# A change to a kernel

A Trainium2 kernel in raw Bass. Each change is traced through the code before it is run; then its result is given, and at the end why.

## The inputs

From the reference program:

~~~python
D_MODEL = 1024
BATCH = 1
SEQ = 256
DEPTH = 2
N_META = 16
Q_BLOCK = 128
EPS = 1e-6
SSM_WIDTH = 256
SSM_GROUP = 16
SSM_GROUPS = SSM_WIDTH // SSM_GROUP
SSM_STATE = 64
DIFF_HEADS = 4
DIFF_QK_DIM = 64
DIFF_V_DIM = 2 * DIFF_QK_DIM
DIFF_WIDTH = DIFF_HEADS * DIFF_V_DIM
FOX_HEADS = 4
FOX_HEAD_DIM = 64
FOX_WIDTH = FOX_HEADS * FOX_HEAD_DIM
MIX_WIDTH = SSM_WIDTH + DIFF_WIDTH + FOX_WIDTH
IN_SPLIT = (SSM_WIDTH, DIFF_WIDTH, DIFF_WIDTH, DIFF_WIDTH,
            FOX_WIDTH, FOX_WIDTH, FOX_WIDTH, FOX_HEADS)
IN_WIDTH = SSM_WIDTH + 3 * DIFF_WIDTH + 3 * FOX_WIDTH + FOX_HEADS
D_FF_DENSE = 2816
N_EXPERTS = 8
TOP_K = 2
D_FF_EXPERT = 3584
N_DENSE = (DEPTH + 1) // 2
N_MOE = DEPTH // 2
kernel_name = "hymba_s5_diffattn_fox_moe_trunk"
~~~

The reference program's inputs, by name, type and shape:

~~~text
x: float32 [1, 256, 1024]
meta_tokens: float32 [16, 1024]
norm_mix_g: float32 [2, 1024]
w_in: float32 [2, 1024, 2564]
w_out: float32 [2, 1024, 1024]
ssm_lambda_re: float32 [2, 16, 64]
ssm_lambda_im: float32 [2, 16, 64]
ssm_log_dt: float32 [2, 16]
ssm_b_re: float32 [2, 16, 64, 16]
ssm_b_im: float32 [2, 16, 64, 16]
ssm_c_re: float32 [2, 16, 16, 64]
ssm_c_im: float32 [2, 16, 16, 64]
ssm_d: float32 [2, 16, 16]
ssm_w_glu: float32 [2, 256, 512]
diff_lambda_q1: float32 [2, 64]
diff_lambda_k1: float32 [2, 64]
diff_lambda_q2: float32 [2, 64]
diff_lambda_k2: float32 [2, 64]
diff_subln_g: float32 [2, 128]
fox_forget_b: float32 [2, 4]
norm_ffn_g: float32 [2, 1024]
dense_w1: float32 [1, 1024, 2816]
dense_w3: float32 [1, 1024, 2816]
dense_w2: float32 [1, 2816, 1024]
moe_router: float32 [1, 1024, 8]
moe_w1: float32 [1, 8, 1024, 3584]
moe_w3: float32 [1, 8, 1024, 3584]
moe_w2: float32 [1, 8, 3584, 1024]
final_norm_g: float32 [1024]
~~~

## The kernel

This version passes the check below. Parts that the changes do not touch are left out, as marked.

~~~python
import math
import concourse.bass as bass
from concourse import mybir
from contextlib import ExitStack
F32 = mybir.dt.float32
I32 = mybir.dt.int32
F32R = mybir.dt.float32r
ALU = mybir.AluOpType
ACT = mybir.ActivationFunctionType
AX = mybir.AxisListType
P = 128
DEPTH = 2
D = 1024
KD = D // P
N_META, SEQ = 16, 256
L = N_META + SEQ
TT = [(0, 128), (128, 128), (256, 16)]
# ... lines 18 to 23 left out
FF = 2816
NFF = FF // P
# ... lines 26 to 29 left out
MAGIC = 12582912.0
LN2_HI, LN2_LO = 0.693359375, -2.12194440e-4
SIN_2PI = 6.2831850
NEG = -1.0e30
SLOT = 4096
# ... lines 35 to 40 stand in the diff
def heads_last(u):
    return UNITS[u][2] == 1
def head_unit(kind, h):
    return UNITS.index((kind, h, 1))
def build(nc, a, out):
    ctx = ExitStack()
    with ctx:
        ctx.enter_context(nc.allow_non_contiguous_dma(reason="small parameter loads"))
        def sb(name, cols, dt=F32):
            return ctx.enter_context(nc.sbuf_tensor(name, [P, cols], dt))
        ring_at = -(-nc.sbuf_base // 32) * 32
        ring = sb("weight_ring", RING * SLOT)
        late = sb("late_region", 2 * SLOT)
        res_at = ring_at + 4 * (RING + 2) * SLOT
        region = {n: sb(n, KD * L) for n in ("resT", "mixedT", "hT", "cosT", "sinT", "foxqk")}
        attn = sb("attn_temps", 2720)
        bank = [ctx.enter_context(nc.psum_tensor(f"bank{i}", [P, 512], F32)) for i in range(8)]
        def cut(tensor, start, *dims):
            n = math.prod(dims)
            v = tensor[:, start:start + n]
            if len(dims) == 2:
                v = v.rearrange("p (a b) -> p a b", b=dims[1])
            if len(dims) == 3:
                v = v.rearrange("p (a b c) -> p a b c", b=dims[1], c=dims[2])
            return v
        resT, hT, mixedT = (cut(region[n], 0, KD, L) for n in ("resT", "hT", "mixedT"))
        cosT, sinT = (cut(region[n], 0, NST, L) for n in ("cosT", "sinT"))
        fqa, fka = cut(region["foxqk"], 0, FH, L), cut(region["foxqk"], FH * L, FH, L)
        sqT = mixedT
        dqT, dkT = cut(late, 0, DH, L), cut(late, 1088, DH, L)
        uT = cut(late, 2176, 2, L)
        vtok = cut(late, 2720, 3, 768)
# ... lines 73 to 80 stand in the diff
        a_buf = cut(attn, 2176, 2, L)
        aT_tail = cut(late, 7744, 2, 3, 64)
        aT = cut(late, 5024, 2, 2, 2 * P)
        o_buf_t, sq_o_t, rs_t = sb("o_buf", 2 * L), sb("o_square", 2 * L), sb("rstd", L)
        rs0_t = sb("rstd_first", L)
        o_buf, sq_o = cut(o_buf_t, 0, 2, L), cut(sq_o_t, 0, 2, L)
        fgz, fgm, fgc = (cut(attn, i * L, L) for i in range(3))
        ys, yq, ye, gy = (cut(region["cosT"], i * 544, 2, L) for i in range(4))
        glu_e = cut(region["sinT"], 0, 2, L)
        racc = cut(region["foxqk"], 0, RT, D)
        mhT = cut(region["hT"], 0, KD, SEQ)
        htok = cut(region["cosT"], 0, RT, D)
        g_ffn_b, g_fin_b = cut(region["sinT"], 0, D), cut(region["sinT"], D, D)
        ysb = cut(region["hT"], 0, D)
        def split_pair(name, at, *dims):
            n = math.prod(dims)
            pair = []
            for i, part in enumerate(("hi", "lo")):
# ... lines 99 to 104 stand in the diff
        e1, g_e = cut(attn, 0, 2, 512), cut(region["hT"], 1024, 2, 512)
        sel, selg, scat = cut(attn, 1024, RT, P), cut(attn, 1280, RT, P), cut(attn, 1536, SEQ)
        const_t = sb("constants", 6 * P + 2 * L + 9)
        ident, avgD, avgV, onesF, tri, slot_iota = (cut(const_t, i * P, P) for i in range(6))
        time_iota, ones_row = cut(const_t, 6 * P, L), cut(const_t, 6 * P + L, L)
# ... lines 110 to 127 left out
        router_t = sb("router", KD * NE)
        router = cut(router_t, 0, KD, NE)
# ... lines 130 to 133 left out
        events = {}
        def ev(name):
            if name not in events:
                events[name] = ctx.enter_context(nc.semaphore(name))
# ... lines 138 to 143 stand in the diff
        mchunk_used = ctx.enter_context(nc.semaphore("expert_chunk_used"))
        groups = {}
        def open_group(pe, name):
            n = len(groups)
            groups[name] = (n % 6, n // 6)
            if n >= 6:
                pe.wait_ge(bank_free[n % 6], n // 6)
            return bank[n % 6]
        def close_group(ins, name):
            ins.then_inc(bank_full[groups[name][0]], 1)
        def take(eng, name):
            b, use = groups[name]
            eng.wait_ge(bank_full[b], use + 1)
            return bank[b]
        def release(ins, name):
            ins.then_inc(bank_free[groups[name][0]], 1)
        def evacuated(eng, name):
            b, use = groups[name]
            eng.wait_ge(bank_free[b], use + 1)
        class Chain:
            def __init__(self, eng, sem):
                self.eng, self.sem, self.base, self.n = eng, sem, 0, 0
            def __call__(self, ins):
# ... lines 167 to 175 stand in the diff
            for name, lo, hi in (("u", 0, 256), ("fvg", 2304, 2564), ("dq", 256, 768), ("dk", 768, 1280),
                                 ("dv", 1280, 1792), ("fqk", 1792, 2304)):
                chunk(f"{name}{l}", w_in[:, :, lo:hi], KD, hi - lo)
# ... lines 179 to 200 stand in the diff
        order += [(NFB - 1, "w2")]
        NC = 2 * len(order)
        assert NC % MRING == 0 and NC % SPLITS == 0
        def mslot(c):
            return ring[:, (c % MRING) * HALF:(c % MRING) * HALF + HALF]
        def expert_chunk(e, c):
            (fb, kind), half = order[c // 2], c % 2
            if kind == "w2":
                lo = 512 * fb + 256 * half
                src = a["moe_w2"][0, e, lo:lo + 256, :].rearrange("(k p) n -> p k n", p=P)
                return src, mslot(c).rearrange("p (k n) -> p k n", n=D)
            src = a[f"moe_{kind}"][0, e, 512 * half:512 * half + 512, 512 * fb:512 * fb + 512]
            return src.rearrange("(k p) n -> p k n", p=P), mslot(c).rearrange("p (k n) -> p k n", n=512)
        def last_chunk(fb, kind):
            return 2 * order.index((fb, kind)) + 1
        silu_after = {last_chunk(fb, "w1"): fb for fb in range(NFB)}
        gate_after = {last_chunk(fb, "w3"): fb for fb in range(NFB)}
        turn_after = {last_chunk(fb + 1, "w1"): fb for fb in range(NFB - 1)}
        FIRST_DOWN = last_chunk(0, "w2") - 1
        SCATTER_AFTER = last_chunk(3, "w3") + 1
# ... lines 221 to 223 left out
        SSM_AT = [{5: 0, 7: 1, 8: 2, 10: 3, 11: 4}, {0: 0, 1: 1, 3: 2, 4: 3, 6: 4, 7: 5, 9: 6, 10: 7}]
        def phase_tile(engine, step, i, tmp):
            step(engine.tensor_scalar(sinT[:, i, :], time_iota, sm(192)[:, i:i + 1], None, ALU.mult))
            step(engine.tensor_scalar(cosT[:, i, :], sinT[:, i, :], 0.25, None, ALU.add))
# ... lines 228 to 233 stand in the diff
            def mm(o, lhsT, rhs, start, stop):
                return nc.tensor.matmul(o, lhsT, rhs, start=start, stop=stop)
            def done_with_chunk(ins):
                ins.then_inc(chunk_used, 1)
            def transposed_params():
                pe.wait_ge(ev("identity_ready"), 2)
                pe.wait_ge(ev("params_loaded"), 16 * N_PARAM)
                b = open_group(pe, "prm")
                close_group(nc.tensor.transpose(b[:, 0:70], rows_t[0:70, :], ident[0:70, 0:70]), "prm")
                pe.wait_ge(ev("dt_wide_ready"), 1)
                b = open_group(pe, "ldt")
                close_group(nc.tensor.transpose(b[:, 0:16], dt_wide[0:16, :], ident[0:16, 0:16]), "ldt")
            def ssm_weights(l):
                pe.wait_ge(ev(f"b_blocks{l}"), 1)
                b = open_group(pe, f"bT{l}")
# ... lines 249 to 252 left out
                close_group(ins, f"bT{l}")
                pe.wait_ge(ev(f"c_blocks{l}"), 1)
                b = open_group(pe, f"cT{l}")
                for i in range(4):
                    ins = nc.tensor.transpose(b[:, i * P:(i + 1) * P], c_exp[:, i, :], ident)
                close_group(ins, f"cT{l}")
            def feature_norm(n):
                b = open_group(pe, f"ssq{n}")
                for k in range(KD):
# ... lines 262 to 264 left out
                    if k == KD // 2:
                        pe.wait_ge(ev(f"squares_dve{n}"), 1)
                    ins = mm(b[:, 0:L], avgD, sqT[:, k, :], k == 0, k == KD - 1)
                close_group(ins, f"ssq{n}")
            def project(n, name, w, lo, m, rhs_ready):
                b = open_group(pe, name)
                for k in range(KD):
                    if rhs_ready:
                        pe.wait_ge(ev(f"h{n}"), k + 1)
                    ins = mm(b[0:m, 0:L], w[:, k, lo:lo + m], hT[:, k, :], k == 0, k == KD - 1)
                close_group(ins, name)
                return ins
            def ssm_in(l, i):
                r = i % 4
                if i == 0:
                    evacuated(pe, f"bT{l}")
                    evacuated(pe, f"z{l}u1")
                for c in range(2):
                    name = f"bu{l}{i}{c}"
                    b = open_group(pe, name)
# ... lines 285 to 295 left out
            def mixer_inputs(l, n):
                steps = []
                def feature(cname, key, cols, last):
                    def f(key=key, cols=cols, last=last):
                        w = chunk_ready(pe, f"{cname}{l}")
                        ins = project(n, f"z{l}{key}", w, cols[0], cols[1], False)
                        if last:
                            pe.wait_ge(bank_full[groups[f"z{l}{key}"][0]], groups[f"z{l}{key}"][1] + 1)
                            pe.sem_inc(chunk_used, 1)
                    steps.append(f)
                def tokens(cname, key, cols, t, last):
                    def f():
# ... lines 308 to 314 left out
                        if last:
                            pe.wait_ge(bank_full[groups[name][0]], groups[name][1] + 1)
                            pe.sem_inc(chunk_used, 1)
# ... lines 318 to 322 left out
                pe.wait_ge(bank_full[groups[name][0]], groups[name][1] + 1)
                pe.sem_inc(chunk_used, 1)
# ... lines 325 to 347 left out
            def scores(l, u):
                kind, h, t = UNITS[u]
# ... lines 350 to 378 left out
            def values(l, u):
                kind, h, _ = UNITS[u]
# ... lines 381 to 428 left out
            def mix_ready(l, k):
                if k == 0:
                    pe.wait_ge(ev(f"ssm_out{l}"), 2)
                elif k == 2:
                    pe.wait_ge(ev(f"diff_out{l}"), DH)
                elif k == 6:
                    for h in range(FH):
                        evacuated(pe, f"o{l}_{head_unit('f', h)}")
            def output_projection_features(l):
                for half in range(2):
                    w = chunk_ready(pe, f"out{l}{half}")
                    for m in range(4):
                        name = f"r{l}{4 * half + m}"
                        b = open_group(pe, name)
                        for k in range(KD):
                            if half == 0 and m == 0:
                                mix_ready(l, k)
                            ins = mm(b[:, 0:L], w[:, k, P * m:P * m + P], mixedT[:, k, :], k == 0, k == KD - 1)
                        close_group(ins, name)
                    pe.wait_ge(bank_full[groups[name][0]], groups[name][1] + 1)
                    pe.sem_inc(chunk_used, 1)
            def output_projection_tokens(l):
                for half in range(2):
                    w = chunk_ready(pe, f"out{l}{half}")
                    for t in range(RT):
                        tok = slice(N_META + P * t, N_META + P * t + P)
                        name = f"rt{t}{half}"
                        b = open_group(pe, name)
                        for k in range(KD):
                            if half == 0 and t == 0:
                                mix_ready(l, k)
                            mm(b[:, :], mixedT[:, k, tok], w[:, k, :], k == 0, False)
                        for j in range(4):
                            ins = mm(b[:, P * j:P * j + P], resT[:, 4 * half + j, tok], ident, False, j == 3)
# ... lines 463 to 495 stand in the diff
                b = open_group(pe, f"xT{k}")
                for t, (q0, qn) in enumerate(TT):
                    ins = nc.tensor.transpose(b[:, q0:q0 + qn], xtok[0:qn, t, P * k:P * k + P], ident[0:qn, 0:qn])
                close_group(ins, f"xT{k}")
            for l in range(DEPTH):
# ... lines 501 to 504 left out
                if l == 0:
                    output_projection_features(l)
                    feature_norm(1)
                    dense()
            output_projection_tokens(1)
            for j in range(4):
                b = open_group(pe, f"mh{j}")
# ... lines 512 to 517 left out
                close_group(ins, f"mh{j}")
            for t in range(RT):
                b = open_group(pe, f"lg{t}")
                for k in range(KD):
                    if t == 0 and k % 2 == 0:
                        evacuated(pe, f"mh{k // 2}")
                    ins = mm(b[:, 0:NE], mhT[:, k, P * t:P * t + P], router[:, k, :], k == 0, k == KD - 1)
                close_group(ins, f"lg{t}")
            chosen = sm(48, 16)
            pe.wait_ge(ev("chosen"), 1)
            for name, mats in (("rank0", [(tri, 0)]), ("rank1", [(onesF, 0), (tri, 1)]),
                               ("count", [(onesF, 0), (onesF, 1)])):
                b = open_group(pe, name)
                for i, (m, t) in enumerate(mats):
                    ins = mm(b[:, 0:NE], m, chosen[:, NE * t:NE * t + NE], i == 0, i == len(mats) - 1)
                close_group(ins, name)
            n_groups = len(groups)
# ... lines 535 to 537 left out
            def gather(n):
                pe.wait_ge(ev("sel_ready"), n + 1)
                for d in range(KD):
                    b = bank[2 + d // 4]
                    for t in range(RT):
                        ins = mm(b[:, P * (d % 4):P * (d % 4) + P], htok[:, t, P * d:P * d + P], sel[:, t, :],
# ... lines 544 to 561 left out
            def turn(j, fb):
                pe.wait_ge(ev("g_ready"), 7 * j + fb + 1)
                for i in range(4):
                    ins = nc.tensor.transpose(bank[4][:, P * i:P * i + P], g_e[:, fb % 2, P * i:P * i + P], ident)
                ins.then_inc(ev("turned"), 1)
            def down(j, fb):
                pe.wait_ge(ev("turn_split"), 7 * j + fb + 1)
                for half in range(2):
                    c = 2 * order.index((fb, "w2")) + half
                    pe.wait_ge(ev("split_lo"), NC * j + c + 1)
                    for i in range(2):
                        f = slice(P * (2 * half + i), P * (2 * half + i) + P)
                        for col in range(2):
                            w = slice(D * i + 512 * col, D * i + 512 * col + 512)
                            ins = three(bank[6 + col][:, :], gT_hi[:, fb % 2, f], gT_lo[:, fb % 2, f],
                                        w_hi[:, c % SPLITS, w], w_lo[:, c % SPLITS, w],
                                        fb == 0 and half == 0 and i == 0, fb == 6 and half == 1 and i == 1)
                    ins.then_inc(mchunk_used, 1)
            def scatter(n):
                pe.wait_ge(ev("scat_evac"), n + 1)
                pe.wait_ge(ev("y_evac"), 2 * n + 2)
                for i in range(4):
                    t, half = i // 2, i % 2
                    mm(bank[2 + i][:, :], scat[:, P * t:P * t + P], ysb[:, 512 * half:512 * half + 512],
# ... lines 586 to 589 left out
            with pe.Fori(0, n_jobs) as j:
                pe.wait_ge(ev("gather_split"), j + 1)
                for fb in range(NFB):
                    if fb == 1:
                        pe.wait_ge(ev("added"), 4 * j + 4)
                    up(j, fb, "w1")
# ... lines 596 to 599 left out
                    up(j, fb, "w3")
                    if fb == 3:
                        pe.wait_ge(ev("selg_ready"), j + 1)
                        for t in range(RT):
                            ins = nc.tensor.transpose(bank[5][:, P * t:P * t + P], selg[:, t, :], ident)
                        ins.then_inc(ev("scat_turned"), 1)
                    if fb:
                        down(j, fb - 1)
                turn(j, NFB - 1)
                gather(j + 1)
                down(j, NFB - 1)
            scatter(n_jobs)
# ... lines 612 to 627 stand in the diff
                    ee = e if c + MRING < NC else e + 1
                    sp.wait_ge(ev("split_lo"), NC * e + c + 1)
                    if (c + MRING) % NC == FIRST_DOWN:
                        sp.sem_inc(ev("down_claimed"), 1)
                    load(ee, (c + MRING) % NC)
            for c in range(MRING, NC):
                sp.wait_ge(ev("split_lo"), NC * (NE - 1) + c - MRING + 1)
                load(NE - 1, c)
            sp.wait_ge(ev("jobs_ready"), 1)
            n_jobs = sp.value_load(ints[0:1, 3:4], min_val=NE, max_val=MAX_JOBS)
            with sp.If(n_jobs > NE):
                with sp.Fori(NE, n_jobs) as j:
                    e = sp.value_load(ints[0:1, bass.ds(j - NE, 1)], min_val=0, max_val=NE - 1)
                    for c in range(NC):
                        sp.wait_ge(ev("split_lo"), NC * j + c - MRING + 1)
                        if c in (0, 2, FIRST_DOWN):
                            sp.sem_inc(ev("down_claimed"), 1)
                        load(e, c)
            sp.wait_ge(ev("out_ready"), 2)
            for t in range(RT):
                sp.dma_start(out[0, P * t:P * t + P, :], racc[:, t, :]).then_inc(ev("out_stored"), 16)
            sp.wait_ge(ev("out_stored"), 16 * RT)
        @block.gpsimd
        def _(pool):
# ... lines 652 to 668 left out
            setup(g.memset(avgD, 1.0 / D))
# ... lines 670 to 686 left out
            for l in range(DEPTH):
# ... lines 688 to 691 left out
                pool.sem_inc(ev(f"phases{l}"), 1)
                step = Chain(pool, ev(f"pool_steps{l}"))
                for i in range(NST):
# ... lines 695 to 698 left out
                    w0, w1 = w_scan[:, i % 2, 0, :], w_scan[:, i % 2, 1, :]
# ... lines 700 to 709 left out
            for c in range(SPLITS):
                pool.wait_ge(mslot_full[c], 16 * (NC // MRING) * n_jobs)
                pool.sem_inc(mslot_full[c], 16)
        @block.scalar
        def _(act):
# ... lines 715 to 720 left out
            def param(dst, src):
                act.dma_start(dst, src).then_inc(ev("params_loaded"), 16)
# ... lines 723 to 745 left out
            def squares(n, count):
                act.wait_ge(ev(f"res{n}"), 4)
                if n:
                    act.wait_ge(ev(f"res{n}"), count)
                nc.scalar.activation(sqT[:, 0:4, :], resT[:, 0:4, :], ACT.Square).then_inc(ev(f"squares_act{n}"), 1)
            def copy(dst, src):
                return nc.scalar.activation(dst, src, ACT.Copy)
# ... lines 753 to 785 left out
            def mixer_evac(l):
                def tokens(key, cols, t):
                    b = take(act, f"z{l}{key}{t}")
                    qn, at = TT[t][1], 512 if key == "fv" else 0
# ... lines 790 to 803 left out
                def fox(i):
                    act.wait_ge(ev("fox_select"), 2)
                    b = take(act, f"z{l}fqk{i}")
                    dst, h = (fqa, fka)[i // 2], 2 * (i % 2)
# ... lines 808 to 826 left out
            def glu(l):
                for m in range(2):
                    b = take(act, f"glu{l}{2 + m}")
                    release(nc.scalar.activation(glu_e[:, m, :], b[:, 0:L], ACT.Exp, scale=-1.0), f"glu{l}{2 + m}")
            def exps(l, u):
                kind, h, t = UNITS[u]
                kmax = sum(TT[t])
                act.wait_ge(ev(f"scores{l}"), u + 1)
                for m in range(2 if kind == "d" else 1):
                    at = 321 + 4 * (u % 3) + m
                    nc.scalar.activation(e_buf[u % 3][:, m, 0:kmax], s_buf[u % 3][:, m, 0:kmax], ACT.Exp,
                                         bias=small[:, at:at + 1], accum_out=small[:, at + 2:at + 3]
                                         ).then_inc(ev(f"exps{l}{kind}"), 1)
            def probs_evac(l, u):
                kind, h, t = UNITS[u]
                name = f"at{l}_{u}"
                b = take(act, name)
                tiles = b[:, 0:3 * P].rearrange("p (k q) -> p k q", q=P)
                if h is None:
                    dst = aT_tail[:, "df".index(kind), :, :].rearrange("p k (h q) -> p k h q", q=16)
                    src = b[:, 0:3 * P].rearrange("p (k h q) -> p k h q", h=4, q=TAIL)[:, :, :, TAIL - 16:TAIL]
                    for kt, (_, kn) in enumerate(TT):
                        ins = copy(dst[0:kn, kt, :, :], src[0:kn, kt, :, :])
                else:
                    ins = copy(aT[:, h % 2, 0:t + 1, P * t:P * t + P], tiles[:, 0:t + 1, :])
                release(ins, name)
            def head_out(l, u):
                kind, h, _ = UNITS[u]
                name = f"o{l}_{u}"
                b = take(act, name)
                if kind == "f":
                    release(copy(mixedT[64 * (h % 2):64 * (h % 2) + 64, 6 + h // 2, :], b[0:64, 0:L]), name)
# ... lines 859 to 861 left out
                release(copy(o_buf[:, h % 2, :], b[:, 0:L]), name)
                evacuated(act, name)
                nc.scalar.activation(sq_o[:, h % 2, :], o_buf[:, h % 2, :], ACT.Square).then_inc(ev(f"o_square{l}"), 1)
            def attention(l, evacuations):
# ... lines 866 to 868 left out
                for u in range(len(UNITS) + 2):
# ... lines 870 to 874 left out
                        head_out(l, u - 1)
                    if u >= 2 and heads_last(u - 2) and UNITS[u - 2][0] == "d":
                        head_rstd(l, u - 2)
                    if u < len(UNITS):
# ... lines 879 to 884 stand in the diff
            act.wait_ge(ev("lam_dots"), 4)
            nc.scalar.activation(sm(32, 4), sm(36, 4), ACT.Exp).then_inc(ev("lam_exp"), 1)
            params_turned()
            for l in range(DEPTH):
# ... lines 889 to 901 stand in the diff
                    norm_rstd(2)
            for half in range(2):
                for t in range(RT):
                    b = take(act, f"rt{t}{half}")
                    release(copy(racc[:, t, 512 * half:512 * half + 512], b[:, :]), f"rt{t}{half}")
# ... lines 907 to 909 left out
            evacuated(act, "rt01")
            evacuated(act, "rt11")
# ... lines 912 to 915 left out
            for j in range(4):
                b = take(act, f"mh{j}")
                release(copy(mhT[:, 2 * j:2 * j + 2, :], b[:, :].rearrange("p (k t) -> p k t", k=2)), f"mh{j}")
            act.wait_ge(ev("margin"), 1)
            nc.scalar.activation(sm(104, 2), sm(106, 2), ACT.Exp).then_inc(ev("margin_exp"), 1)
            def split_hi(j, m):
                act.wait_ge(mslot_full[m % MRING], 16 * ((NC // MRING) * j + m // MRING + 1))
                copy(w_hi[:, m % SPLITS, :], mslot(m)).then_inc(ev("split_hi"), 1)
            def gather_hi():
                for b in range(2):
                    copy(h_hi[:, 4 * b:4 * b + 4, :], bank[2 + b][:, :].rearrange("p (k s) -> p k s", k=4)
                         ).then_inc(ev("gather_hi"), 1)
            def turn_hi(j, fb):
                act.wait_ge(ev("turned"), 7 * j + fb + 1)
                copy(gT_hi[:, fb % 2, :], bank[4][:, :]).then_inc(ev("turn_hi"), 1)
            act.wait_ge(chunk_used, len(chunks))
            for m in range(SPLITS):
# ... lines 933 to 937 left out
            with act.Fori(0, n_jobs) as j:
                for c in range(NC):
# ... lines 940 to 942 left out
                    if c == NC - 1:
                        copy(ysb[:, 0:512], bank[6][:, :]).then_inc(ev("y_evac"), 1)
                    if c in silu_after:
                        fb = silu_after[c]
                        nc.scalar.activation(e1[:, fb % 2, :], bank[2 * (fb % 2)][:, :], ACT.Silu
                                             ).then_inc(ev("silu_done"), 1)
                    split_hi(j, c + SPLITS)
                    if c in turn_after:
                        turn_hi(j, turn_after[c])
                    if c == SCATTER_AFTER:
                        act.wait_ge(ev("scat_turned"), j + 1)
                        copy(scat, bank[5][:, 0:SEQ]).then_inc(ev("scat_evac"), 1)
# ... lines 955 to 963 left out
        def _(dve):
            v = nc.vector
            step = Chain(dve, ev("dve_steps"))
            for k in range(KD):
# ... lines 968 to 970 left out
                dve.sem_inc(ev("res0"), 1)
# ... lines 972 to 979 left out
            def normalise(n):
                l, kind = n // 2, n % 2
# ... lines 982 to 993 left out
            def discretise(l):
# ... lines 995 to 1019 left out
                dve.sem_inc(ev(f"angles{l}"), 1)
                for i in range(NST // 2):
                    phase_tile(v, step, i, rs_t[:, :] if l else t_dve)
                dve.sem_inc(ev(f"phases{l}"), 1)
            def coefficients(l):
# ... lines 1025 to 1050 left out
                dve.sem_inc(ev(f"b_blocks{l}"), 1)
# ... lines 1052 to 1054 left out
                dve.sem_inc(ev(f"c_blocks{l}"), 1)
            def ssm_scan(l, i):
# ... lines 1057 to 1061 left out
                w0, w1 = w_scan[:, i % 2, 0, :], w_scan[:, i % 2, 1, :]
# ... lines 1063 to 1072 left out
                v.tensor_tensor_scan(w1, m, w1, 0.0, ALU.mult, ALU.add).then_inc(ev(f"w_ready{l}"), 1)
# ... lines 1074 to 1100 left out
            def glu(l):
# ... lines 1102 to 1105 left out
                for m in range(2):
# ... lines 1107 to 1109 left out
                    dve.sem_inc(ev(f"ssm_out{l}"), 1)
            def unit_scores(l, u):
                kind, h, t = UNITS[u]
                kmax = sum(TT[t])
                maps = 2 if kind == "d" else 1
                for m in range(maps):
                    name = f"s{l}_{u}_{m}"
                    b = take(dve, name)
                    release(v.scalar_tensor_tensor(s_buf[u % 3][:, m, 0:kmax], b[:, 0:kmax], SCALE,
                                                   mask[:, t, 0:kmax], ALU.mult, ALU.add), name)
                    evacuated(dve, name)
                at = 321 + 4 * (u % 3)
                v.tensor_reduce(small[:, at:at + maps], s_buf[u % 3][:, 0:maps, 0:kmax], AX.X, ALU.max,
                                negate=True).then_inc(ev(f"scores{l}"), 1)
            def unit_probs(l, u):
                kind, h, t = UNITS[u]
                kmax = sum(TT[t])
                maps = 2 if kind == "d" else 1
                done = 2 * (u + 1) if kind == "d" else u + 1 - KIND_UNITS
                dve.wait_ge(ev(f"exps{l}{kind}"), done)
                if u >= 2:
                    take(dve, f"at{l}_{u - 2}")
                at = 321 + 4 * (u % 3) + 2
                su = small[:, at:at + 2]
                step(v.reciprocal(su[:, 0:maps], su[:, 0:maps]))
                o, e = a_buf[:, u % 2, 0:kmax], e_buf[u % 3][:, :, 0:kmax]
                if kind == "d":
# ... lines 1137 to 1142 left out
            def head_norm(l, h):
                b = take(dve, f"hn{l}_{h}")
                dve.wait_ge(ev(f"head_rstd_first{l}"), h + 1)
                rsqrt(b[:, 0:L], f"hn{l}_{h}")
                v.scalar_tensor_tensor(mixedT[:, 2 + h, :], o_buf[:, h % 2, :], sm(46 + l, 1), rs_t[:, :],
                                       ALU.mult, ALU.mult).then_inc(ev(f"diff_out{l}"), 1)
                dve.wait_ge(ev(f"diff_out{l}"), h + 1)
            def attention(l):
# ... lines 1151 to 1153 left out
                for u in range(len(UNITS) + 2):
# ... lines 1155 to 1157 left out
                        unit_probs(l, u)
                    if u >= 2 and heads_last(u - 2) and UNITS[u - 2][0] == "d":
                        head_norm(l, UNITS[u - 2][1])
                    if u == 1:
# ... lines 1162 to 1180 stand in the diff
            for g in range(2):
                ins = v.tensor_copy(dt_wide[0:16, 64 * g:64 * g + 64], dt_rows[0:16, g:g + 1].to_broadcast([16, 64]))
            ins.then_inc(ev("dt_wide_ready"), 1)
            dve.wait_ge(ev("lam_loaded"), 16 * 4)
# ... lines 1185 to 1193 left out
            evacuated(dve, "prm")
            normalise(0)
            dve.wait_ge(ev("h0"), KD)
            dve.wait_ge(ev("lam_exp"), 1)
            step(v.tensor_tensor(sm(44, 2), sm(34, 2), sm(32, 2), ALU.subtract))
# ... lines 1199 to 1201 left out
            evacuated(dve, "ldt")
# ... lines 1203 to 1207 left out
            for l in range(DEPTH):
                if l == 0:
                    forget_gate(l)
                for i in range(NST):
                    ssm_scan(l, i)
                    if l == 1 and i == 2:
                        forget_gate(l)
# ... lines 1215 to 1227 stand in the diff
            def token_rstd(step, event):
                dve.wait_ge(ev(event), 1)
                step(v.tensor_scalar(sm(116, 2), sm(100, 2), 1.0 / D, EPS, ALU.mult, ALU.add))
                step(v.tensor_tensor(sm(116, 2), sm(116, 2), sm(114, 2), ALU.mult))
# ... lines 1232 to 1245 left out
            for t in range(RT):
                b = take(dve, f"lg{t}")
                release(v.tensor_copy(lg[:, NE * t:NE * t + NE], b[:, 0:NE]), f"lg{t}")
                evacuated(dve, f"lg{t}")
            def first_largest(best, pick):
                step(v.tensor_reduce(best, two(lg), AX.X, ALU.max))
                step(v.tensor_tensor(two(eq), two(lg), best.unsqueeze(2).to_broadcast([P, RT, NE]), ALU.is_equal))
                for t in range(RT):
                    w = slice(NE * t, NE * t + NE)
# ... lines 1255 to 1259 left out
            v.tensor_tensor(sm(106, 2), m2, m1, ALU.subtract).then_inc(ev("margin"), 1)
# ... lines 1261 to 1266 left out
            for t in range(RT):
                w = slice(NE * t, NE * t + NE)
                step(v.tensor_scalar(gate[:, w], sel1[:, w], g1[:, t:t + 1], None, ALU.mult))
                step(v.scalar_tensor_tensor(gate[:, w], sel2[:, w], g2[:, t:t + 1], gate[:, w], ALU.mult, ALU.add))
            for t in range(RT):
                w = slice(NE * t, NE * t + NE)
                b = take(dve, f"rank{t}")
                release(v.scalar_tensor_tensor(pos[:, w], b[:, 0:NE], 1.0, chosen[:, w], ALU.add, ALU.mult), f"rank{t}")
                evacuated(dve, f"rank{t}")
# ... lines 1276 to 1284 left out
            release(v.tensor_scalar(full, b[:, 0:NE], float(P), None, ALU.is_gt), "count")
# ... lines 1286 to 1326 left out
            def add_scattered(n):
                for i in range(4):
                    r = racc[:, i // 2, 512 * (i % 2):512 * (i % 2) + 512]
                    dve.wait_ge(ev("scattered"), 4 * n + i + 1)
                    v.tensor_tensor(r, r, bank[2 + i][:, :], ALU.add).then_inc(ev("added"), 1)
# ... lines 1332 to 1336 left out
            first = moe_step.n
# ... lines 1338 to 1340 left out
            with dve.Fori(0, n_jobs) as j:
                moe_step.base, moe_step.n = STEPS * j + first, 0
                for c in range(NC):
                    if c == GATHER_AFTER:
                        turn_lo(j, NFB - 1)
                    if c == NC - 1:
                        dve.wait_ge(mchunk_used, NC * j + NC)
                        v.tensor_copy(ysb[:, 512:D], bank[7][:, :]).then_inc(ev("y_evac"), 1)
# ... lines 1349 to 1374 left out
            dve.sem_inc(ev("final_ready"), 1)
# ... lines 1376 to 1398 left out
~~~

## The check

Each version is built for the chip and then run in the instruction-level simulator with its race detector on. The run must end, and the outputs must be finite and agree with the reference within bounds. A version can fail by a data race, a semaphore race, a deadlock, NaN or inf, wrong values, a read of memory that it has not written, or a refusal by the build. The simulator fills memory that was never written with NaN and refuses most reads of bytes that still belong to an earlier tile.

## Change 1, to the kernel above

~~~diff
--- before.py
+++ after.py
@@ -35,6 +35,8 @@
 RING = 5
 HALF = SLOT // 2
 MRING, SPLITS = 7, 3
+DRAW = 4
+DPARTS = [(0, 12), (12, 10)]
 TAIL = 32
 UNITS = [u for k in ("d", "f") for u in [(k, None, 2)] + [(k, h, t) for h in range(4) for t in range(2)]]
 KIND_UNITS = len(UNITS) // 2
@@ -73,8 +75,8 @@
         w_scan = cut(late, 5024, 2, 2, L)
         x_ssm = cut(late, 6112, 2, 2, L)
         t_dve, t_pool = cut(late, 7200, L), cut(late, 7472, L)
-        gT = cut(late, 0, NFF, L)
-        silu_t = cut(late, NFF * L, 2, L)
+        silu_t = cut(late, 2 * DPARTS[0][1] * L, 2, L)
+        g_raw = cut(region["mixedT"], 0, 2, L)
         xtok = cut(late, 0, 3, D)
         s_buf = [cut(attn, 0, 2, L), cut(attn, 544, 2, L), cut(region["sinT"], 1088, 2, L)]
         e_buf = [cut(attn, 1088, 2, L), cut(attn, 1632, 2, L), cut(region["sinT"], 544, 2, L)]
@@ -99,6 +101,11 @@
                 t = nc.alloc_sbuf_tensor_at(f"{name}_{part}", [P, n], F32R, offset=at + 4 * n * i)
                 pair.append(t[:, :].rearrange("p (a b) -> p a b", b=dims[-1]))
             return pair
+        dw_hi, dw_lo = split_pair("dense_weights", ring_at + 4 * DRAW * HALF, SPLITS, HALF)
+        dg_hi, dg_lo = split_pair("dense_gT", ring_at + 4 * RING * SLOT, DPARTS[0][1], L)
+        dh_hi, dh_lo = (nc.alloc_sbuf_tensor_at(f"dense_hT_{part}", [P, KD * L], F32R, offset=res_at + 4 * KD * L * at
+                                                )[:, :].rearrange("p (a b) -> p a b", b=L)
+                        for part, at in (("hi", 6), ("lo", 2)))
         w_hi, w_lo = split_pair("weights", ring_at + 4 * MRING * HALF, SPLITS, HALF)
         gT_hi, gT_lo = split_pair("expert_gT", res_at, 2, 512)
         h_hi, h_lo = split_pair("expert_hT", res_at + 4 * KD * L, KD, P)
@@ -138,6 +145,7 @@
             return events[name]
         bank_full = [ctx.enter_context(nc.semaphore(f"bank_full{b}")) for b in range(6)]
         bank_free = [ctx.enter_context(nc.semaphore(f"bank_free{b}")) for b in range(6)]
+        dslot_full = [ctx.enter_context(nc.semaphore(f"dense_slot_full{s}")) for s in range(DRAW)]
         slot_full = [ctx.enter_context(nc.semaphore(f"slot_full{s}")) for s in range(RING)]
         chunk_used = ctx.enter_context(nc.semaphore("chunk_used"))
         mslot_full = [ctx.enter_context(nc.semaphore(f"expert_slot_full{s}")) for s in range(MRING)]
@@ -167,9 +175,12 @@
                 self.n += 1
                 ins.then_inc(self.sem, 1)
                 self.eng.wait_ge(self.sem, self.base + self.n)
-        chunks = []
+        chunks, FIRST_PART = [], 8
+        def slot_of(i):
+            return (i if i < FIRST_PART else i - FIRST_PART) % RING
         def chunk(name, src, k, cols):
-            v = ring[:, (len(chunks) % RING) * SLOT:(len(chunks) % RING) * SLOT + k * cols]
+            at = slot_of(len(chunks)) * SLOT
+            v = ring[:, at:at + k * cols]
             chunks.append((name, src, v.rearrange("p (k n) -> p k n", n=cols)))
         for l in range(DEPTH):
             w_in = a["w_in"][l, :, :].rearrange("(k p) n -> p k n", p=P)
@@ -179,22 +190,28 @@
             w_out = a["w_out"][l, :, :].rearrange("(k p) n -> p k n", p=P)
             for half in range(2):
                 chunk(f"out{l}{half}", w_out[:, :, 512 * half:512 * half + 512], KD, 512)
-            if l == 0:
-                w1, w3 = (a[n][0, :, :].rearrange("(k p) n -> p k n", p=P) for n in ("dense_w1", "dense_w3"))
-                w2 = a["dense_w2"][0, :, :].rearrange("(k p) n -> p k n", p=P)
-                for fb in range(0, FF, 512):
-                    n = min(512, FF - fb)
-                    chunk(f"w1_{fb}", w1[:, :, fb:fb + n], KD, n)
-                    chunk(f"w3_{fb}", w3[:, :, fb:fb + n], KD, n)
-                for half in range(2):
-                    for f in range(0, NFF, 8):
-                        n = min(8, NFF - f)
-                        chunk(f"w2_{half}_{f}", w2[:, f:f + n, 512 * half:512 * half + 512], n, 512)
+            assert len(chunks) == FIRST_PART * (l + 1)
         where = {c[0]: i for i, c in enumerate(chunks)}
         def chunk_ready(pe, name):
             i = where[name]
-            pe.wait_ge(slot_full[i % RING], 16 * (i // RING + 1))
+            pe.wait_ge(slot_full[slot_of(i)], 16 * sum(slot_of(c) == slot_of(i) for c in range(i + 1)))
             return chunks[i][2]
+        dense_order = []
+        for f0, n in DPARTS:
+            dense_order += [(kind, f, 2, None) for f in range(f0, f0 + n, 2) for kind in ("w1", "w3")]
+            dense_order += [("w2", f, min(4, f0 + n - f), half) for half in range(2) for f in range(f0, f0 + n, 4)]
+        NDC = len(dense_order)
+        def dense_chunk(c):
+            kind, f, n, half = dense_order[c]
+            if kind == "w2":
+                src = a["dense_w2"][0, P * f:P * (f + n), 512 * half:512 * half + 512]
+            else:
+                src = a[f"dense_{kind}"][0, :, P * f:P * (f + n)]
+            return src.rearrange("(k p) n -> p k n", p=P), n * (512 if kind == "w2" else D)
+        def dslot(c):
+            return ring[:, (c % DRAW) * HALF:(c % DRAW) * HALF + dense_chunk(c)[1]]
+        def dsplit(c):
+            return (c + 1) % SPLITS
         order = [(0, "w1"), (0, "w3")]
         for fb in range(1, NFB):
             order += [(fb, "w1"), (fb, "w3"), (fb - 1, "w2")]
@@ -228,6 +245,12 @@
             for tab in (sinT, cosT):
                 step(engine.tensor_scalar(tmp, tab[:, i, :], MAGIC, -MAGIC, ALU.add, ALU.add))
                 step(engine.tensor_tensor(tab[:, i, :], tab[:, i, :], tmp, ALU.subtract))
+        dense_done, downs = {}, []
+        def dense_used(eng, c):
+            if isinstance(dense_done[c], str):
+                take(eng, dense_done[c])
+            else:
+                eng.wait_ge(ev("dense_down_used"), dense_done[c])
         block = ctx.enter_context(nc.Block())
         @block.tensor
         def _(pe):
@@ -463,33 +486,51 @@
                         close_group(ins, name)
                     pe.wait_ge(bank_full[groups[name][0]], groups[name][1] + 1)
                     pe.sem_inc(chunk_used, 1)
+            def dense_up(c):
+                kind, f0, n, _ = dense_order[c]
+                pe.wait_ge(ev("dense_split_lo"), c + 1)
+                wh, wl = (w[:, dsplit(c), :].rearrange("p (k n) -> p k n", k=KD) for w in (dw_hi, dw_lo))
+                for f in range(f0, f0 + n):
+                    name = f"f{'a' if kind == 'w1' else 'b'}{f}"
+                    b, cols = open_group(pe, name), slice(P * (f - f0), P * (f - f0) + P)
+                    for k in range(KD):
+                        if c == 0 and f == 0:
+                            pe.wait_ge(ev("dense_h_lo"), k + 1)
+                        mm(b[:, 0:L], wh[:, k, cols], dh_hi[:, k, :], k == 0, False)
+                        mm(b[:, 0:L], wh[:, k, cols], dh_lo[:, k, :], False, False)
+                        ins = mm(b[:, 0:L], wl[:, k, cols], dh_hi[:, k, :], False, k == KD - 1)
+                    close_group(ins, name)
+                dense_done[c] = name
+            def dense_down(c, part):
+                kind, f0, n, half = dense_order[c]
+                first, count = DPARTS[part]
+                pe.wait_ge(ev("dense_split_lo"), c + 1)
+                wh, wl = (w[:, dsplit(c), 0:512 * n].rearrange("p (k n) -> p k n", k=n) for w in (dw_hi, dw_lo))
+                names = [f"y{part}{4 * half + m}" for m in range(4)]
+                bs = [open_group(pe, name) if f0 == first else bank[groups[name][0]] for name in names]
+                for m in range(4):
+                    cols = slice(P * m, P * m + P)
+                    for f in range(f0, f0 + n):
+                        if half == 0 and m == 0:
+                            pe.wait_ge(ev("dense_g_lo"), f + 1)
+                        mm(bs[m][:, 0:L], wh[:, f - f0, cols], dg_hi[:, f - first, :], f == first, False)
+                        mm(bs[m][:, 0:L], wh[:, f - f0, cols], dg_lo[:, f - first, :], False, False)
+                        ins = mm(bs[m][:, 0:L], wl[:, f - f0, cols], dg_hi[:, f - first, :], False,
+                                 f == first + count - 1)
+                    if f0 + n == first + count:
+                        close_group(ins, names[m])
+                        dense_done[c] = names[m]
+                if f0 + n < first + count:
+                    downs.append(c)
+                    ins.then_inc(ev("dense_down_used"), 1)
+                    dense_done[c] = len(downs)
             def dense():
-                for fb in range(0, FF, 512):
-                    w1, w3 = chunk_ready(pe, f"w1_{fb}"), chunk_ready(pe, f"w3_{fb}")
-                    for i in range(min(512, FF - fb) // P):
-                        f = fb // P + i
-                        project(1, f"fa{f}", w1, P * i, P, f == 0)
-                        project(1, f"fb{f}", w3, P * i, P, False)
-                    pe.wait_ge(bank_full[groups[f"fb{f}"][0]], groups[f"fb{f}"][1] + 1)
-                    pe.sem_inc(chunk_used, 2)
-                for half in range(2):
-                    bs = [open_group(pe, f"y{4 * half + m}") for m in range(4)]
-                    for f0 in range(0, NFF, 8):
-                        w = chunk_ready(pe, f"w2_{half}_{f0}")
-                        fn = min(8, NFF - f0)
-                        for m in range(4):
-                            for f in range(f0, f0 + fn):
-                                if half == 0 and m == 0:
-                                    evacuated(pe, f"fb{f}")
-                                ins = mm(bs[m][:, 0:L], w[:, f - f0, P * m:P * m + P], gT[:, f, :],
-                                         f == 0, f == NFF - 1)
-                            if f0 + fn == NFF:
-                                close_group(ins, f"y{4 * half + m}")
-                        if f0 + fn < NFF:
-                            ins.then_inc(chunk_used, 1)
-                        else:
-                            pe.wait_ge(bank_full[groups[f"y{4 * half + 3}"][0]], groups[f"y{4 * half + 3}"][1] + 1)
-                            pe.sem_inc(chunk_used, 1)
+                for c in range(NDC):
+                    kind, f, _, _ = dense_order[c]
+                    if kind == "w2":
+                        dense_down(c, int(f >= DPARTS[1][0]))
+                    else:
+                        dense_up(c)
             pe.wait_ge(ev("identity_ready"), 2)
             pe.wait_ge(ev("x_loaded"), 16 * 4)
             for k in range(KD):
@@ -612,16 +653,34 @@
         @block.sync
         def _(sp):
             sp.wait_ge(ev("x_loaded"), 16 * 4)
-            for i, (name, src, dst) in enumerate(chunks):
+            def stream(i):
+                _, src, dst = chunks[i]
+                sp.dma_start(dst, src).then_inc(slot_full[slot_of(i)], 16)
+            for i in range(FIRST_PART):
                 if i >= RING:
                     sp.wait_ge(chunk_used, i - RING + 1)
-                sp.dma_start(dst, src).then_inc(slot_full[i % RING], 16)
+                stream(i)
+            for c in range(NDC):
+                if c < DRAW:
+                    sp.wait_ge(chunk_used, max(i for i in range(FIRST_PART) if slot_of(i) == c // 2) + 1)
+                else:
+                    sp.wait_ge(ev("dense_split_lo"), c - DRAW + 1)
+                sp.dma_start(dslot(c).rearrange("p (k n) -> p k n", k=dense_chunk(c)[0].shape[1]), dense_chunk(c)[0]
+                             ).then_inc(dslot_full[c % DRAW], 16)
+            for i in range(FIRST_PART, len(chunks)):
+                if i >= FIRST_PART + RING:
+                    sp.wait_ge(chunk_used, i - RING + 1)
+                elif slot_of(i) < DRAW // 2:
+                    sp.wait_ge(ev("dense_split_lo"), NDC)
+                else:
+                    dense_used(sp, NDC - 1)
+                stream(i)
             def load(e, c):
                 src, dst = expert_chunk(e, c)
                 sp.dma_start(dst, src).then_inc(mslot_full[c % MRING], 16)
             n = len(chunks)
             for c in range(MRING):
-                sp.wait_ge(chunk_used, n - RING + (c // 2 - n) % RING + 1)
+                sp.wait_ge(chunk_used, n - RING + (c // 2 - n + FIRST_PART) % RING + 1)
                 load(0, c)
             with sp.Fori(0, NE - 1) as e:
                 for c in range(NC):
@@ -879,6 +938,28 @@
                         probs_evac(l, u)
                     if u == 4:
                         glu(l)
+            def dense_split_hi(c):
+                n = dense_chunk(c)[1]
+                act.wait_ge(dslot_full[c % DRAW], 16 * (c // DRAW + 1))
+                if c >= SPLITS:
+                    dense_used(act, c - SPLITS)
+                copy(dw_hi[:, dsplit(c), 0:n], dslot(c)).then_inc(ev("dense_split_hi"), 1)
+            def dense():
+                for c in range(NDC):
+                    kind, f0, n, _ = dense_order[c]
+                    if kind == "w1":
+                        for f in range(f0, f0 + n):
+                            b = take(act, f"fa{f}")
+                            if f >= 2:
+                                evacuated(act, f"fb{f - 2}")
+                            release(nc.scalar.activation(silu_t[:, f % 2, :], b[:, 0:L], ACT.Silu), f"fa{f}")
+                    if c + SPLITS < NDC:
+                        dense_split_hi(c + SPLITS)
+                    if kind == "w3":
+                        for f in range(f0, f0 + n):
+                            act.wait_ge(ev("dense_g"), f + 1)
+                            copy(dg_hi[:, f - (f0 >= DPARTS[1][0]) * DPARTS[1][0], :], g_raw[:, f % 2, :]
+                                 ).then_inc(ev("dense_g_hi"), 1)
             nc.scalar.preload_act_table_set("natural_log_exp_and_others")
             squares(0, 8)
             norm_rstd(0)
@@ -889,13 +970,16 @@
                 attention(l, mixer_evac(l))
                 if l == 0:
                     load_ssm(1)
+                    dense_split_hi(0)
+                    dense_split_hi(1)
                     squares(1, 8)
                     norm_rstd(1)
-                    for f in range(NFF):
-                        b = take(act, f"fa{f}")
-                        if f >= 2:
-                            evacuated(act, f"fb{f - 2}")
-                        release(nc.scalar.activation(silu_t[:, f % 2, :], b[:, 0:L], ACT.Silu), f"fa{f}")
+                    for k in range(KD):
+                        act.wait_ge(ev("h1"), k + 1)
+                        copy(dh_hi[:, k, :], hT[:, k, :]).then_inc(ev("dense_h_hi"), 1)
+                    act.wait_ge(chunk_used, FIRST_PART)
+                    dense_split_hi(2)
+                    dense()
                     ssm_tables(1)
                     nc.scalar.preload_act_table_set("natural_log_exp_and_others")
                     squares(2, 8)
@@ -1162,19 +1246,44 @@
                         gelu_end(l)
                     if u == 5:
                         glu(l)
-            def dense():
-                for f in range(NFF):
-                    evacuated(dve, f"fa{f}")
-                    s = silu_t[:, f % 2, :]
-                    bb = take(dve, f"fb{f}")
-                    release(v.tensor_tensor(gT[:, f, :], s, bb[:, 0:L], ALU.mult), f"fb{f}")
-                    evacuated(dve, f"fb{f}")
-            def add_residual(prefix, n):
-                for k in range(KD):
+            def add_residual(prefix, n, tiles=range(KD)):
+                for k in tiles:
                     b = take(dve, f"{prefix}{k}")
                     release(v.tensor_tensor(resT[:, k, :], resT[:, k, :], b[:, 0:L], ALU.add), f"{prefix}{k}")
                     evacuated(dve, f"{prefix}{k}")
-                    dve.sem_inc(ev(f"res{n}"), 1)
+                    if n is not None:
+                        dve.sem_inc(ev(f"res{n}"), 1)
+            def dense_split_lo(c):
+                n = dense_chunk(c)[1]
+                dve.wait_ge(ev("dense_split_hi"), c + 1)
+                v.tensor_tensor(dw_lo[:, dsplit(c), 0:n], dslot(c), dw_hi[:, dsplit(c), 0:n].bitcast(F32), ALU.subtract
+                                ).then_inc(ev("dense_split_lo"), 1)
+            def dense_input():
+                for k in range(KD):
+                    dve.wait_ge(ev("dense_h_hi"), k + 1)
+                    v.tensor_tensor(dh_lo[:, k, :], hT[:, k, :], dh_hi[:, k, :].bitcast(F32), ALU.subtract
+                                    ).then_inc(ev("dense_h_lo"), 1)
+            def dense():
+                for c in range(NDC):
+                    kind, f0, n, half = dense_order[c]
+                    part = int(f0 >= DPARTS[1][0])
+                    first, count = DPARTS[part]
+                    if kind == "w3":
+                        for f in range(f0, f0 + n):
+                            evacuated(dve, f"fa{f}")
+                            b = take(dve, f"fb{f}")
+                            release(v.tensor_tensor(g_raw[:, f % 2, :], silu_t[:, f % 2, :], b[:, 0:L], ALU.mult), f"fb{f}")
+                            evacuated(dve, f"fb{f}")
+                            dve.sem_inc(ev("dense_g"), 1)
+                    if c + SPLITS < NDC:
+                        dense_split_lo(c + SPLITS)
+                    if kind == "w3":
+                        for f in range(f0, f0 + n):
+                            dve.wait_ge(ev("dense_g_hi"), f + 1)
+                            v.tensor_tensor(dg_lo[:, f - first, :], g_raw[:, f % 2, :], dg_hi[:, f - first, :].bitcast(F32),
+                                            ALU.subtract).then_inc(ev("dense_g_lo"), 1)
+                    if kind == "w2" and f0 + n == first + count:
+                        add_residual(f"y{part}", 2 if part else None, range(4 * half, 4 * half + 4))
             squares(0)
             dve.wait_ge(ev("params_loaded"), 16 * N_PARAM)
             dve.wait_ge(ev("constants_ready"), 1)
@@ -1215,13 +1324,16 @@
                 decay(l)
                 attention(l)
                 if l == 0:
+                    dense_split_lo(0)
+                    dense_split_lo(1)
                     add_residual("r0", 1)
                     squares(1)
                     normalise(1)
+                    dense_input()
+                    dense_split_lo(2)
                     discretise(1)
                     dense()
                     coefficients(1)
-                    add_residual("y", 2)
                     squares(2)
                     normalise(2)
                     dve.wait_ge(ev("h2"), KD)
~~~

### Trace

1. The diff in order.
 - Constants `DRAW = 4`, `DPARTS = [(0, 12), (12, 10)]`.
 - `silu_t` moves inside `late`; `g_raw` is new, at the start of `mixedT`; `gT` goes.
 - F32R views are added: `dw_hi/dw_lo` over the ring, `dg_hi/dg_lo` over `late`, `dh_hi/dh_lo` over region indices 6 and 2.
 - Four semaphores `dslot_full`.
 - Ring slots come from `slot_of`; dense weights leave `chunks` for `dense_order`, `dslot`, `dsplit`.
 - `dense_used` waits on a bank or on `dense_down_used`.
 - PE: `dense_up` and `dense_down`, three matmuls per product.
 - SP: mixer chunks, dense chunks, second mixer set, then expert loads with a changed slot formula.
 - ACT: `dense_split_hi`, `dh_hi` copies, `dense`.
 - DVE: low parts, products, residual added in two parts.

2. Sizes, in fp32 columns from `ring_at`. The ring is 5 x 4096 = 20480, with slot 2 = [8192, 12288), slot 3 = [12288, 16384), slot 4 = [16384, 20480). `dslot` uses 4 x 2048, which is slots 0 and 1. `dw_hi` starts at 4 x 2048 = 8192 and has 3 x 2048 columns: piece 0 [8192, 10240), piece 1 [10240, 12288), piece 2 [12288, 14336). `dw_lo` follows: [14336, 16384), [16384, 18432), [18432, 20480). It ends exactly at the ring's end.

3. Late region: `dg_hi` takes 12 x 272 = 3264 columns, `dg_lo` up to 6528, `silu_t` 6528 to 7072. `t_dve` starts at 7200 and `t_pool` at 7472, clear of all three.

4. Does `dh_lo` at index 2 destroy `hT`? Index 2 is `hT` itself (resT 0, mixedT 1, hT 2). `dense_input` computes `dh_lo[k] = hT[k] - dh_hi[k]` onto the same addresses, element for element, after `dense_h_hi >= k + 1`, which ACT raises once its read of `hT[k]` completes. PE reads only after `dense_h_lo >= k + 1`. Index 6 is `attn`, 2720 columns against 2176 needed, and ACT writes it after `h1`, hence after layer 0's attention. This in-place use holds.

5. Chunk counts: part 0 has 12 up chunks and 6 down chunks, part 1 has 10 and 6, so `NDC` = 34. For c = 4, SP waits `dense_split_lo >= 1`, so slot 0 has been read by both engines (the low part waits on `dense_split_hi`). For c = 33 it waits for 30. Each `dslot_full` has one DMA in flight at a time, since the earlier DMA's full count was awaited before that split. No shared-count hazard appears.

6. Banks: the sequence is fa0 fa1 fb0 fb1 fa2 fa3 and so on. fb2 needs fa0 released, done by ACT at its own w1 step. y00 to y03 open over fb8, fb9, fa10, fa11, all released by earlier steps. Down half 1 reopens banks after `add_residual` of half 0, which runs after `dense_split_lo(c + 3)`; that needs only PE's finish of chunk c. No circular wait. Intermediate down chunks raise `dense_down_used` from the last matmul, and the Trainium skill's tensor engine page states that MATMULs complete in program order, so that one increment covers the chunk.

7. `g_raw`: the product for f + 2 reuses a half after DVE waited on `dense_g_hi >= f + 1`, so ACT's read is over; DVE's own read of it is earlier in its FIFO. `squares(2)` overwrites `mixedT` after `res2`, which only part 1 increments, after all of `dg_lo`. The reuse of `dg_hi` at f = 12 follows `dense_g >= 13`, hence bank_full of fb12, hence all part 0 downs. Closed.

8. First split pieces against the mixer's weights. `dsplit(c)` returns `(c + 1) % SPLITS`: c = 0 gives piece 1, c = 1 piece 2, c = 2 piece 0. Mixer chunks are u, fvg, dq, dk, dv, fqk, out00, out01 = 0 to 7, in slots 0, 1, 2, 3, 4, 0, 1, 2. So out01 (chunk 7) has 8 x 512 = 4096 columns and fills slot 2, [8192, 12288). SP streams it once `chunk_used >= 3`.

9. Question: where does split 0 write, and is out01 finished by then? `dense_split_hi(0)` writes `dw_hi` piece 1 = [10240, 12288), which is the second half of slot 2, the k = 4..7 rows of out01. Its waits are `act.wait_ge(dslot_full[0], 16)` and nothing else, since `c >= SPLITS` is false. The DMA behind it waited for `max(i ... slot_of(i) == 0) + 1` = 6 used chunks, that is through fqk. Chunk 7's use would need `chunk_used >= 8`.

10. Does anything earlier on ACT supply that order? The calls are `attention(0, ...)`, `load_ssm(1)`, `dense_split_hi(0)`, `dense_split_hi(1)`, `squares(1, 8)`. In `attention`, ACT waits for scores and head outputs, all before `output_projection_features(0)` on PE. The wait `act.wait_ge(chunk_used, FIRST_PART)` comes only before `dense_split_hi(2)`. `squares`, which waits for `res1`, comes after both early splits. The body of `load_ssm` is left out; nothing printed gives it a wait on the output projection.

11. PE side: `output_projection_features(0)` does half 0 with 4 x 8 matmuls, then half 1 reads `w[:, k, ...]` for k = 4..7 of out01 at [10240, 12288). ACT's copy of 2048 columns may run as soon as the last head is evacuated, which is about when PE starts half 0. PE's matmul reads for `r04` and `r05`, the first two tiles of half 1, and ACT's write have no path between them; `chunk_ready` on out01 orders only against its DMA.

12. Other early pieces: `dw_lo` piece 1 is in slot 4 (dv, used). Split 1 writes piece 2 in slot 3 (dk, used) and `dw_lo` piece 2 in slot 4. Split 2 writes piece 0 in slot 2 after `chunk_used >= 8`. Only split 0 is exposed.

13. Second mixer set: chunks 8 and 9 go to slots 0 and 1 after `dense_split_lo >= 34`; 10 to 12 wait for the last PE use. Expert loads: n = 16, c // 2 = 0 gives 16 - 5 + (0 - 16 + 8) % 5 + 1 = 14, so chunk 13, the last in slot 0, is used. Consistent.

14. Weighing: the one fault found is the write of `dw_hi` piece 1 over live out01 weights. Wrong values would follow from it too, but the race detector meets the unordered write and reads first. The forecast is a data race in SBUF between ACT's first split and PE's layer 0 output projection.

Verdict before the run: it fails with a data race (chance of passing: 5 in 100).

### Result

The version failed with a data race.

~~~text
RaceCondition: Single-core race (core 0)
READ(weight_ring) without proper synchronization with prior op WRITE(dense_weights_hi_49) which is Activation instruction #141, but this READ is only synchronized with Activation instructions through #135.
Prior Instruction I-5318 : ACT Activation wait:S[dense_slot_full0]>=16 out=[dt.float32r@dense_weights_hi_49_set+2048:[[6144, 128], [1, 2048]]] in=[dt.float32@weight_ring_set:[[20480, 128], [1, 2048]], 0, 1, 0] func=ActivationFunctionType.Copy  update:S[dense_split_hi]++1
Current Instruction I-685 :  PE Matmult out=[dt.float32@bank1_set:[[512, 128], [1, 272]]] in=[dt.float32@mixedT_set+1088:[[2176, 128], [1, 272]], dt.float32@weight_ring_set+10240:[[20480, 128], [1, 128]]] start_tensor_calc=False stop_tensor_calc=False tile_size=(128, 128) tile_position=(0, 0) 
~~~

## Trying a fix

Steps 8 to 11 already found this fault. The WRITE is I-5318, `dense_weights_hi_49` at offset 2048, piece 1, waiting only on `dense_slot_full0`. The READ is I-685 on PE, `weight_ring` at 10240, inside out01. A repair must keep both early pieces, high and low, out of slot 2.

~~~diff
--- before.py
+++ after.py
@@ -102,5 +102,7 @@
                 pair.append(t[:, :].rearrange("p (a b) -> p a b", b=dims[-1]))
             return pair
-        dw_hi, dw_lo = split_pair("dense_weights", ring_at + 4 * DRAW * HALF, SPLITS, HALF)
+        dw = nc.alloc_sbuf_tensor_at("dense_weights", [P, 2 * SPLITS * HALF], F32R, offset=ring_at + 4 * DRAW * HALF
+                                     )[:, :].rearrange("p (a t b) -> p a t b", t=2, b=HALF)
+        dw_hi, dw_lo = dw[:, :, 0, :], dw[:, :, 1, :]
         dg_hi, dg_lo = split_pair("dense_gT", ring_at + 4 * RING * SLOT, DPARTS[0][1], L)
         dh_hi, dh_lo = (nc.alloc_sbuf_tensor_at(f"dense_hT_{part}", [P, KD * L], F32R, offset=res_at + 4 * KD * L * at
~~~

Each piece now holds its high and low halves side by side and fills one slot: piece 0 is slot 2, piece 1 slot 3, piece 2 slot 4. Splits 0 and 1 land on dk and dv, used before the DMA's wait for six chunks; split 2 keeps its wait for `FIRST_PART`. The total stays 12288 columns and no wait moves, so no new cycle appears. What remains is the strided view and a second fault hidden by the first. Chance of passing: 87 in 100.

The patched version failed with a data race.

~~~text
RaceCondition: Single-core race (core 0)
WRITE(mixedT) without proper synchronization with prior op READ(mixedT) which is DVE instruction #422, but this WRITE is only synchronized with DVE instructions through #420.
Prior Instruction I-7039 : DVE TensorTensor wait:S[dense_g_hi]>=1 out=[dt.float32r@dense_gT_lo_51_set:[[3264, 128], [1, 272]]] in=[dt.float32@mixedT_set:[[2176, 128], [1, 272]], dt.float32@dense_gT_hi_50_set:[[3264, 128], [1, 272]]] op=AluOpType.subtract  update:S[dense_g_lo]++1
Current Instruction I-7046 : DVE TensorTensor wait:S[bank_full0]>=22 out=[dt.float32@mixedT_set:[[2176, 128], [1, 272]]] in=[dt.float32@late_region_set+6528:[[8192, 128], [1, 272]], dt.float32@bank0_set:[[512, 128], [1, 272]]] op=AluOpType.mult  update:S[bank_free0]++1
~~~

### A second try, on top of the first

The first fault is gone: the message now names `mixedT`, a second fault that the first one hid. I-7039 is DVE reading `g_raw` half 0 as the low part of f = 0 is formed; its wait is `dense_g_hi` at 1 and it raises `dense_g_lo` to 1. I-7046 is the product of f = 2, which takes bank 0 and overwrites that half. DVE is synchronised with itself only through #420, and the read is #422. The change set this off by sharing two halves of `g_raw`: the wait on `dense_g_hi` covers ACT's read only. Step 7 rested DVE's own read on its FIFO, which this check does not take as completion. The repair must wait, before product f, for the low part of f - 2, which is count f - 1 of `dense_g_lo`.

~~~diff
--- before.py
+++ after.py
@@ -1275,4 +1275,6 @@
                             evacuated(dve, f"fa{f}")
                             b = take(dve, f"fb{f}")
+                            if f >= 2:
+                                dve.wait_ge(ev("dense_g_lo"), f - 1)
                             release(v.tensor_tensor(g_raw[:, f % 2, :], silu_t[:, f % 2, :], b[:, 0:L], ALU.mult), f"fb{f}")
                             evacuated(dve, f"fb{f}")
~~~

Low parts up to f0 - 1 are issued before the products of f0 and f0 + 1, so the counts f0 - 1 and f0 can always be reached and no cycle appears. An increment beyond the wait follows the counted ones in DVE's order. Other reuses checked, of `silu_t`, `dg_lo`, `dw_hi` and `dh_lo`, pass through a wait on ACT or PE. The remaining risk is a third fault in left-out lines or in layer 1's reuse of `late`. Chance of passing: 84 in 100.

The patched version passed the check.

The run confirms both hunks together: the check ends in a pass, though not on a chip. The `dw` hunk had carried the run past the first fault; the `dense_g_lo` wait was not tested alone. The patch cures both faults. Count f - 1 is exactly the low part of f - 2, so no wider order is added. For the second pair the runs show only that the check asks for the wait: DVE already issued the two instructions in this order. Both early splits stay, and no further place shows a fault. The first try said that a repair must keep the early pieces out of slot 2, which is too strong. Moving both early splits on ACT behind the wait for `FIRST_PART`, and their low parts on DVE behind `dense_input()`, would order the first pair as well; that was not run.

## Why change 1 failed

The deciding rule is in the code: a compute instruction may rewrite a buffer only after a wait or an explicit drain that covers its last reader. Before the change the dense weights were ring chunks themselves, so SP's `chunk_used` wait stood between `out01`'s last use and any write over its slot. The copy of split 0 into `dw_hi` bypasses that wait.

A chip is exposed too: the Trainium skill's architecture overview calls unsynced concurrent access to one memory a real hazard, and PE could multiply by dense weights. Chip values were not run.

The second fault falls under the same rule within one engine: the check accepts a rewrite by DVE only when a wait or an explicit drain covers the completion of DVE's own earlier read, so issue order is not enough. Before the change `gT` had a place for each f and no reader on DVE, so no such rewrite arose. What a chip does with this second pair was not run.

The trace in hindsight. Steps 8 to 11 decided the first fault, and the message confirms both columns. The interval sums, `NDC` = 34, the bank reuse and the 14 in step 13 recount correctly. Step 10 leaned on the left-out body of `load_ssm`; the message, which finds PE synchronised only through Activation #135 and not #141, settles that nothing there ordered the pair.

Step 7 closed `g_raw` with "DVE's own read of it is earlier in its FIFO". That is issue order, and the first try's run refused it. The path through PE does not help: `fb2` needs `dense_split_lo` 4 and the release of `fa0`, both before `dense_g_lo` 1. The step's other waits hold: ACT's read of `g_raw`, `squares(2)` after `res2`, and `dg_hi` at f = 12.

To carry over. When new buffers overlay a ring whose last chunks are still being read, map each early piece to its ring slot and compare the `chunk_used` count its writer really inherits with the count that frees that slot. For any buffer that is reused, list each reader, the writing engine's own included, and find what orders the rewrite after each of them. This check asks for a wait, direct or inherited, or an explicit drain, even where reader and writer are both DVE instructions.
